# A change to a kernel

A Trainium2 kernel in raw Bass. Each change is traced through the code before it is run; then its result is given, and at the end why.

## The inputs

From the reference program:

~~~python
D_MODEL = 1024
BATCH = 1
SEQ = 1024
DEPTH = 2
GRID_W = 64
CTX_LEN = 256
NORM_EPS = 1e-6
ROPE_BASE = 10000.0
Q_BLOCK = 128
MLA_HEADS = 6
MLA_Q_RANK = 256
MLA_KV_RANK = 128
MLA_NOPE = 64
MLA_ROPE = 32
MLA_V = 64
MLA_WIDTH = MLA_HEADS * MLA_V
MLA_SCALE = (MLA_NOPE + MLA_ROPE) ** -0.5
SWA_HEADS = 6
SWA_KV_HEADS = 2
SWA_REP = SWA_HEADS // SWA_KV_HEADS
SWA_HEAD_DIM = 64
SWA_WINDOW = 128
SWA_WIDTH = SWA_HEADS * SWA_HEAD_DIM
SWA_SCALE = SWA_HEAD_DIM ** -0.5
CONV_CH = 256
CONV_K = 3
MIX_WIDTH = MLA_WIDTH + SWA_WIDTH + CONV_CH
IN_SPLITS = (MLA_Q_RANK, MLA_KV_RANK, MLA_ROPE, SWA_WIDTH, SWA_KV_HEADS * SWA_HEAD_DIM, SWA_KV_HEADS * SWA_HEAD_DIM, CONV_CH, CONV_CH, CONV_CH)
IN_WIDTH = sum(IN_SPLITS)
N_EXPERTS = 16
EXPERT_FF = 512
EC_CAPACITY_FACTOR = 2
N_MOD = 6
DEPTH_2 = 1
CHUNK = 64
PLE_DIM = 256
ROPE_THETA = 10000.0
GLA_HEADS = 4
GLA_WIDTH = D_MODEL // 2
GLA_DK = GLA_WIDTH // 2 // GLA_HEADS
GLA_DV = GLA_WIDTH // GLA_HEADS
GLA_GATE_RANK = 16
def setup_inputs(seed=0):
    out = dict(first_inputs(seed))
    for name, value in second_inputs(seed + 1).items():
        if name != "x":
            out[name + "_2"] = value
    return out
def setup_inputs(seed=0):
    import zlib
    import numpy as np
    out = dict(_drawn_inputs(seed))
    spreads = {}
    factors = {'norm1_g': 4.116,
     'mla_q_norm_g': 8.0,
     'mla_kv_norm_g': 8.0,
     'swa_sink': 8.0,
     'norm2_g': 4.761,
     'b_a_2': 2.957,
     'lam_q2_2': 8.0,
     'lam_k2_2': 8.0,
     'norm_ple_2': 3.056}
    for name, (base, spread) in spreads.items():
        noise = np.random.default_rng([zlib.crc32(name.encode()), seed]).standard_normal(out[name].shape)
        drawn = base * np.exp(spread * noise) if base else spread * noise
        out[name] = __import__('jax').numpy.asarray(drawn.astype(out[name].dtype))
    for name, factor in factors.items():
        out[name] = (out[name] * factor).astype(out[name].dtype)
    return out
~~~

## The kernel

This version passes the check below. Parts that the changes do not touch are left out, as marked.

~~~python
from contextlib import ExitStack, contextmanager
import math
import numpy as np
import concourse.bass as bass
from concourse import mybir
F32 = mybir.dt.float32
F32R = mybir.dt.float32r
BF16 = mybir.dt.bfloat16
U32 = mybir.dt.uint32
I32 = mybir.dt.int32
ALU = mybir.AluOpType
ACT = mybir.ActivationFunctionType
AX = mybir.AxisListType
P = 128
D = 1024
KD = D // P
NCTX, NLAT = 256, 1024
NT = NCTX + NLAT
TT = NT // P
CT = NCTX // P
EPS = 1e-6
LAYERS = 2
NE, FF = 16, 512
CAP_L, CAP_C = 2 * NLAT // NE, 2 * NCTX // NE
SLOTS = CAP_L + CAP_C
MLA_H, MLA_SCALE = 6, 96 ** -0.5
SWA_H, SWA_SCALE = 6, 64 ** -0.5
GRID_W = 64
ALL = [(0, NCTX), (NCTX, 512), (NCTX + 512, 512)]
LAT = ALL[1:]
XT0 = 0
HT0 = XT0 + KD * NT
PR0 = HT0 + KD * NT
FREE0 = PR0 + 15 * NT
ARENA = 50000
SEL0 = ARENA - 160
def sl(i, n=1):
    return bass.ds(i, n)
def flat(ap):
    return ap.rearrange("p a n -> p (a n)")
class Links:
    def __init__(self, eng, sem):
        self.eng, self.sem, self.n, self.base = eng, sem, 0, 0
    def __call__(self, ins):
        self.n += 1
        ins.then_inc(self.sem, 1)
        self.eng.wait_ge(self.sem, self.base + self.n)
class Kernel:
    def __init__(self, nc, ctx, aps, columns):
# ... lines 50 to 55 left out
        ctx.enter_context(nc.sbuf_tensor("arena", [P, ARENA], F32))
        self.psum = ctx.enter_context(nc.psum_tensor("psum", [P, 8 * 512], F32))
        self.bank = [self.psum[:, 512 * b:512 * (b + 1)] for b in range(8)]
        self.pools = [[ctx.enter_context(nc.semaphore(f"stage{k}_{i}")) for i in range(44)] for k in range(2)]
        self.swdge = [[ctx.enter_context(nc.semaphore(f"rows{l}_{i}")) for i in range(7)] for l in range(LAYERS)]
        self.turn = 0
        def const(name, shape, dt=F32):
# ... lines 63 to 68 stand in the diff
        self.cond_e = const("cond_e", [P, 2 * KD])
        self.mods = const("mods", [P, LAYERS * 6 * KD, 2])
        self.dec, self.blast = const("dec", [P, 2 * 16]), const("blast", [P, 2 * 16])
        self.lam, self.dgain = const("lam", [P, 4]), const("dgain", [P, 4])
        self.negsink = const("negsink", [P, 6 * LAYERS])
# ... lines 74 to 97 left out
    def part(self, off, *shape):
# ... lines 99 to 102 left out
        mine, before = self.pools[self.turn % 2], self.pools[(self.turn + 1) % 2]
# ... lines 104 to 107 left out
                def _(pool):
                    pool.sem_clear(range(before[0].num, before[-1].num + 1))
# ... lines 110 to 116 left out
def linear(k, M, KT, chunks, w_tile, rhs, evac, engines, wide=P, wring=FREE0, before=None, more=None):
    C = len(chunks)
    ring = k.at(wring, 2, KT * wide)
    with k.stage() as (block, sem):
        loaded, full, free = sem(2), sem(2 * C), sem(2 * C)
        own = {"act": sem(), "dve": sem()}
        pre = sem()
        if more:
            more(block, sem)
        @block.sync
        def _(sp):
            if before:
                before(sp, pre)
            def body(i, first, js=(0, 1)):
                for j in js:
                    if not first:
                        sp.wait_ge(full[j * C + C - 1], i)
                    sp.dma_start(ring[:, j, :], w_tile(2 * i + j)).then_inc(loaded[j], 16)
            halves(sp, M, body)
# ... lines 136 to 149 left out
        def drain(eng, name):
            link = Links(eng, own[name])
            def body(i, first, js=(0, 1)):
                n0 = link.n
# ... lines 154 to 168 left out
            def _(act):
                drain(act, "act")
        if "dve" in engines:
            @block.vector
            def _(dve):
                drain(dve, "dve")
# ... lines 175 to 188 left out
class Modulation:
    GROUPS, SLOTS, G = 12, 4, 4
# ... lines 191 to 195 left out
        self.loaded, self.made, self.taken, self.turned, self.own = sem(self.SLOTS), sem(), sem(), sem(), sem()
    def groups(self, eng, body, start=0):
        loop(eng, self.GROUPS // self.SLOTS, lambda i, first: [body(i, j, first) for j in range(self.SLOTS)])
    def load(self, sp, which="all"):
# ... lines 200 to 204 left out
        if which in ("first", "all"):
            for j in range(self.SLOTS):
                body(0, j, True)
        if which in ("rest", "all"):
# ... lines 209 to 232 left out
    def take(self, act):
        def body(i, j, first):
# ... lines 235 to 238 left out
            act.activation(self.rows[0:2, j % 2, :], self.k.bank[self.banks[j % 2]][0:2, :], ACT.Copy).then_inc(self.taken, 1)
# ... lines 240 to 242 left out
        link = Links(dve, self.own)
# ... lines 244 to 249 left out
        for which, name in ((0, "norm1_g"), (1, "norm2_g")):
# ... lines 251 to 254 left out
def setup(k):
    a = k.a
    x, e = k.cond, k.cond_e
    with k.stage() as (block, sem):
        ld, cl, ex, ld2, xin, cond_set = [sem() for _ in range(6)]
        m = Modulation(k, 0, sem, PR0, (0, 1), 2)
        @block.sync
        def _(sp):
            sp.dma_start(x[:, :], a["cond"]).then_inc(ld2, 16)
            sp.dma_start(k.ident[:, :], a["ident"]).then_inc(ld, 16)
            m.load(sp, "first")
            sp.dma_start(k.vec[:, :], a["vec"]).then_inc(ld, 16)
            sp.dma_start(k.bmask[:, :], a["band_mask"]).then_inc(ld, 16)
            m.load(sp, "rest")
            sp.dma_start(k.at(XT0, KD, NT), a["x"]).then_inc(xin, 16)
            sp.wait_ge(xin, 16)
        @block.tensor
        def _(pe):
            pe.wait_ge(cond_set, 1)
            pe.wait_ge(ld, 48)
            m.multiply(pe)
        @block.scalar
        def _(act):
            act.wait_ge(ld2, 16)
            act.activation(e[:, :], x[:, :], ACT.Exp, scale=-1.0).then_inc(ex, 1)
            m.take(act)
        @block.vector
        def _(dve):
            link = Links(dve, cl)
            dve.wait_ge(ex, 1)
            link(dve.tensor_scalar(e[:, :], e[:, :], 1.0, None, ALU.add))
# ... lines 286 to 291 stand in the diff
def to_features(k, src, tiles, t0, out, stage_at, engines=("act", "dve")):
    rows = k.at(stage_at, 2, D)
    srcv = src.rearrange("(t p) n -> t p n", p=P)
    with k.stage() as (block, sem):
        loaded, full, free = sem(2), sem(4), sem(4)
        @block.sync
        def _(sp):
            def body(i, first):
                for j in range(2):
                    if not first:
                        sp.wait_ge(full[2 * j + 1], i)
                    sp.dma_start(rows[:, j, :], tile_of(srcv, 2 * i + j)).then_inc(loaded[j], 16)
            loop(sp, tiles // 2, body)
        @block.tensor
        def _(pe):
            def body(i, first):
                for j in range(2):
                    pe.wait_ge(loaded[j], 16 * i + 16)
                    for q in range(2):
# ... lines 311 to 313 left out
                        for f in range(4):
                            c0 = (4 * q + f) * P
# ... lines 316 to 328 left out
            def _(act):
                drain(act, (0,))
        @block.vector
        def _(dve):
            drain(dve, (1,) if engines[0] == "act" else (0, 1))
def copy(eng, out, in_):
    if "Scalar" in type(eng).__name__:
        return eng.activation(out, in_, ACT.Copy)
    return eng.tensor_copy(out, in_)
class Norm:
    def __init__(self, k, sem, src, dst, KT, chunks, gain, shift, at_, width=D, each=False, parts=None,
# ... lines 340 to 348 left out
        self.squared, self.summed, self.own, self.biased, self.rooted, self.scaled = [sem() for _ in range(6)]
        self.hi_set, self.even_set, self.odd_set, self.shifted = [sem() for _ in range(4)]
    def act(self, act):
# ... lines 352 to 360 left out
        def finish(c):
            t0, n, kts = work[c]
            for s, kt in enumerate(kts, upto[c]):
                x = dst[:, kt, t0:t0 + n]
                if self.parts:
                    act.wait_ge(self.scaled, s + 1)
                    out = self.parts[0](kt, t0, n)
                    act.activation(out, x, ACT.Identity, bias=self.shift(kt, t0) if self.shift else 0.0).then_inc(self.hi_set, 1)
# ... lines 369 to 401 left out
        link = Links(dve, self.own)
# ... lines 403 to 427 left out
        self.src, self.KT, self.chunks, self.parts = src, KT, chunks, parts
# ... lines 429 to 451 left out
def norm(k, src, dst, KT, chunks, gain, shift, at_=FREE0, width=D, each=False):
# ... lines 453 to 457 left out
def split_linear(k, M, KT, chunks, w_tile, x, evac, engines, wring, make=None, before=None, more=None, whi=None, wide=P):
    C, W = len(chunks), KT * wide
# ... lines 460 to 472 left out
    with k.stage() as (block, sem):
        loaded, full, free = sem(2), sem(2 * C), sem(2 * C)
        w_hi, w_lo, pre = sem(), sem(), sem()
        own = {"act": sem(), "dve": sem()}
        m = make(sem) if make else None
        if more:
            more(block, sem)
# ... lines 480 to 482 left out
        def _(sp):
            def body(i, first, last, js):
                for j in js:
                    if not first:
                        sp.wait_ge(full[j * C + C - 1], i)
                    sp.dma_start(raw[:, j, :], w_tile(2 * i + j)).then_inc(loaded[j], 16)
                if first and before:
                    before(sp, pre)
            walk(sp, body)
# ... lines 492 to 512 left out
        def drain(eng, name, split):
# ... lines 514 to 517 left out
            def body(i, first, last, js):
                n0 = link.n
# ... lines 520 to 535 left out
        def _(act):
            def split(i, j):
                act.wait_ge(loaded[j], 16 * i + 16)
                act.activation(hi[:, j, :], raw[:, j, :], ACT.Copy).then_inc(w_hi, 1)
            drain(act, "act", split)
        @block.vector
        def _(dve):
            def split(i, j):
                dve.wait_ge(w_hi, 2 * i + j + 1)
                dve.tensor_tensor(lo[:, j, :], raw[:, j, :], hi[:, j, :].bitcast(F32), ALU.subtract).then_inc(w_lo, 1)
# ... lines 546 to 556 stand in the diff
    tmpm = k.at(TAB0 + 4 * NLAT + P + 1024, NLAT)
    turned = [SK, SQ, SQ + 1, SQ + 2]
    seq = ([(0, NCTX)] if with_ctx else []) + [(NCTX, NLAT)]
    taps = lambda tap, f: k.vec[:, k.v["conv_w"] + l * 6 + tap * 2 + f:k.v["conv_w"] + l * 6 + tap * 2 + f + 1]
    with k.stage() as (block, sem):
        ld, swapped, used, tfull, tfree, own, own2, z, y = [sem() for _ in range(9)]
        @block.sync
        def _(sp):
            for dst, src in ((cos, "swa_cos"), (sin, "swa_sin"), (mcos, "mla_cos"), (msin, "mla_sin"), (swap, "swap32")):
                sp.dma_start(dst, k.a[src]).then_inc(ld, 16)
        @block.tensor
        def _(pe):
# ... lines 569 to 573 left out
            for g in range(3):
                pe.wait_ge(used, g + 1)
                for t in range(4 * g, min(4 * g + 4, NT // P)):
                    mm = pe.transpose(k.bank[g][:, (t % 4) * P:(t % 4) * P + P], PR[:, SVT, t * P:(t + 1) * P], k.ident[:, :])
                mm.then_inc(tfull, 1)
        @block.scalar
        def _(act):
# ... lines 581 to 590 stand in the diff
            for f in range(2):
                pool.wait_ge(y, f + 1)
                t0 = seq[0][0]
                pool.tensor_tensor(MIX[:, 6 + f, t0:NT], PR[:, CU + f, t0:NT], PR[:, CB + f, t0:NT], ALU.mult)
        @block.vector
        def _(dve):
# ... lines 597 to 611 left out
            for f in range(2):
                dve.wait_ge(z, 2)
                for n, (t0, ln) in enumerate(seq):
                    zz, yy = PR[:, CC + f, :], PR[:, CU + f, :]
                    link(dve.tensor_scalar(yy[:, t0:t0 + ln], zz[:, t0:t0 + ln], taps(1, f), None, ALU.mult))
                    link(dve.scalar_tensor_tensor(yy[:, t0 + 1:t0 + ln], zz[:, t0:t0 + ln - 1], taps(0, f),
                                                  yy[:, t0 + 1:t0 + ln], ALU.mult, ALU.add))
                    ins = dve.scalar_tensor_tensor(yy[:, t0:t0 + ln - 1], zz[:, t0 + 1:t0 + ln], taps(2, f),
                                                   yy[:, t0:t0 + ln - 1], ALU.mult, ALU.add)
                    if n == len(seq) - 1:
# ... lines 622 to 639 stand in the diff
            wide = (wide + 511) // 512 * 512
        cols.append(wide)
# ... lines 642 to 649 stand in the diff
                if n_it > 2:
                    with eng.Fori(1, n_it - 1) as i:
                        body(eng, i, False, False)
                if n_it > 1:
                    body(eng, n_it - 1, False, True)
            return run
        @block.gpsimd
        def _(pool):
            def body(pool, i, first, last):
# ... lines 659 to 664 stand in the diff
            return (i + (1 if s >= B else 0), (s // H) % 2, s % H)
        @block.tensor
        def _(pe):
            def scores(s, i, part):
# ... lines 669 to 698 stand in the diff
                        if g:
# ... lines 700 to 741 stand in the diff
            def exps(s, i):
                it, j, h = tile_and_head(s, i)
                act.wait_ge(nb_set, B * i + s + 1)
# ... lines 745 to 756 stand in the diff
                        act.wait_ge(pt_full, G * (B * i + s) + g + 1)
                        if not (first and s < 2):
                            act.wait_ge(pv_done, B * i + s - 1)
# ... lines 760 to 768 stand in the diff
            link = Links(dve, own)
            def part_max(s, i, part):
                it, j, h = tile_and_head(s, i)
                dve.wait_ge(s_full, NC * (B * i + s) + part + 1)
                c0, n = 1536 * (s % 2) + cols[part], chunks[part][0]
# ... lines 774 to 777 left out
                if NC > 1:
                    link(dve.reduce_max(mx[:, j, h:h + 1], pm[:, s % 2, 0:NC], AX.X))
                if sink is None:
                    ins = dve.tensor_scalar(nb[:, j, h:h + 1], mx[:, j, h:h + 1], -scale, None, ALU.mult)
# ... lines 782 to 804 stand in the diff
                    for g in G_DVE:
                        k0, kn = groups[g]
                        dve.wait_ge(pt_full, G * (B * i + s) + g + 1)
                        if g == 0 and not (first and s < 2):
# ... lines 809 to 846 stand in the diff
    qs = lambda h, q: q[64 * (h % 2):64 * (h % 2) + 64, (h // 2) * P:(h // 2) * P + P]
    row = lambda h: slice(64 * (h % 2), 64 * (h % 2) + 64)
    def masked(pe, to, mask):
        pe.matmul(to, idb, mask, start=False, stop=True, skip_group_check=True)
    def run(n_it, tok, band, nk, chunks, v):
        def load(pool, i, j, q, kk):
            qv = q.rearrange("p (a b) -> p a b", b=P)
# ... lines 854 to 865 stand in the diff
        return pe.matmul(to[:, NCTX:NCTX + P], idb, prev, start=False, stop=True, skip_group_check=True)
    def part1(pe, to, q, kk, h, i, j):
# ... lines 868 to 879 stand in the diff
        c0 = NCTX + (P if j == 0 else 0)
# ... lines 881 to 895 stand in the diff
    def tables(sp, pre):
        sp.dma_start(cos, k.a["mla_cos"]).then_inc(pre, 16)
        sp.dma_start(sin, k.a["mla_sin"]).then_inc(pre, 16)
    def evac_q(eng, m, t0, n, bank, link, free, pre):
        if t0 < NCTX:
            copy(eng, pick(QT, m, t0, n, slice(0, 96)), bank[0:96, 0:n]).then_inc(free, 1)
# ... lines 902 to 910 left out
        eng.tensor_tensor(rot, rot, tmp[64:96, c, :], ALU.add).then_inc(free, 1)
    linear(k, 6, 2, chunks, lambda m: tile_of(k.a["w_uq"][l], m), lambda kt, t0, n: PR[:, CQ + kt, t0:t0 + n],
           evac_q, ["act", "dve", "dve"] if with_ctx else ["dve", "dve"], before=tables)
    def evac_k(eng, m, t0, n, bank, link, free, pre):
# ... lines 915 to 921 stand in the diff
        def _(sp):
            sp.dma_start(w, k.a["w_uv"][l]).then_inc(ld, 16)
        @block.tensor
        def _(pe):
            pe.wait_ge(ld, 16)
            for t in range(NT // P):
                if t >= 8:
                    pe.wait_ge(out_a, 1 + (t - 8) // 2) if t % 2 == 0 else pe.wait_ge(out_v, 1)
                pe.matmul(k.bank[t % 8][:, 0:384], PR[:, CKV, t * P:(t + 1) * P], w, start=True, stop=True).then_inc(full, 1)
        def drain(eng, odd, out):
            for h in range(odd, 6, 2):
# ... lines 933 to 939 stand in the diff
        @block.vector
# ... lines 941 to 947 stand in the diff
            return pool.tensor_copy(q[0:96, :].rearrange("p (a b) -> p a b", b=P), QT[0:96, :, sl(tok(i, j), P)])
        def part(c0, n):
            return n, lambda pe, to, q, kk, h, i, j: pe.matmul(
# ... lines 951 to 958 stand in the diff
def mixed(k, l, with_ctx):
    XT, MIX = k.at(XT0, KD, NT), k.at(HT0, KD, NT)
    def parked(sp, pre):
        sp.dma_start(XT, k.parked).then_inc(pre, 16)
    chunks = ALL if with_ctx else LAT
    parts = token_parts(k, PR0, HT0)
    residual(k, KD, KD, chunks, lambda m: tile_of(k.a["w_o"][l], m), parts, lambda m, t0: mod(k, l, 2, m, t0), parked,
             make=lambda sem: Parts(k, sem, MIX, KD, chunks, parts))
# ... lines 967 to 970 left out
def residual(k, M, KT, chunks, w_tile, rhs, gate, before=None, wring=FREE0, make=None):
    XT = k.at(XT0, KD, NT)
    def evac(eng, m, t0, n, bank, link, free, pre):
# ... lines 974 to 977 left out
        if g is None:
            eng.tensor_tensor(x, bank[:, 0:n], x, ALU.add).then_inc(free, 1)
        else:
            eng.scalar_tensor_tensor(x, bank[:, 0:n], g, x, ALU.mult, ALU.add).then_inc(free, 1)
# ... lines 982 to 988 left out
def norm_and_park(k, parts, XT, chunks, gain, shift, at_, banks):
    made = {}
    def make(sem):
        made["parked"] = sem()
        made["norm"] = Norm(k, sem, XT, XT, KD, chunks, gain, shift, at_, parts=parts, parked=made["parked"], banks=banks)
# ... lines 994 to 999 left out
def first_half(k, l):
    with_ctx = l < LAYERS - 1
    XT, HT, PR = k.at(XT0, KD, NT), k.at(HT0, KD, NT), k.at(PR0, 15, NT)
# ... lines 1003 to 1005 left out
    def evac(m0):
        def put(eng, m, t0, n, bank, link, free, pre):
            copy(eng, pick(PR, m0 + m, t0, n), bank[:, 0:n]).then_inc(free, 1)
# ... lines 1009 to 1013 left out
    def clear_sums(block, sem):
        zeroed, set_ = k.swdge[l][6], sem()
        @block.gpsimd
        def _(pool):
            pool.memset(zeros, 0.0).then_inc(set_, 1)
            pool.wait_ge(set_, 1)
            t = acc.shape[0] // P
            pool.dma_start(acc.rearrange("(t p) n -> p t n", p=P),
                           zeros.rearrange("p (a n) -> p a n", a=1).to_broadcast([P, t, D])).then_inc(zeroed, 16)
            pool.wait_ge(zeroed, 16)
    split_linear(k, 11, KD, rest, lambda m: tile_of(k.a["w_in"][l], m + 4), parts, evac(4), ["dve", "act", "dve"], FREE0,
                 more=clear_sums)
# ... lines 1026 to 1039 left out
def route(k, l, with_ctx):
    HT = k.at(HT0, KD, NT)
    rows, rw = k.at(PR0, 2, D), k.at(PR0 + 2 * D, KD * NE)
    o = PR0 + 2 * D + KD * NE
    sm, st = k.at(o, NT // P, NE), k.at(o + 160, 2, 16)
# ... lines 1045 to 1053 left out
    with k.stage() as (block, sem):
        ld, full, free, sent = sem(), sem(4), sem(4), sem(2)
        m1 = Modulation(k, l + 1, sem, PR0 + 5000, (2, 3), 1) if l + 1 < LAYERS else None
        lg, sub, ex, aff, afft, top, picked, back, own = [sem() for _ in range(9)]
# ... lines 1058 to 1071 left out
        def _(pe):
# ... lines 1073 to 1086 left out
            for t in tiles:
                b = 7 if t < CT else 5 + (t - CT) // 4
                c0 = (t if t < CT else (t - CT) % 4) * P
# ... lines 1090 to 1109 left out
        def _(act):
            out_rows(act, 0)
            act.wait_ge(sub, 1)
            act.activation(sm[:, tiles[0]:, :], sm[:, tiles[0]:, :], ACT.Exp).then_inc(ex, 1)
            if m1:
                m1.take(act)
        @block.vector
        def _(dve):
# ... lines 1118 to 1122 left out
            wide = lambda v: v.rearrange("p (t a) -> p t a", a=1).to_broadcast([P, n, NE])
# ... lines 1124 to 1152 left out
def experts(k, l, with_ctx):
    ring = k.at(HT0, 2, 12 * 1024)
    o = HT0 + 24 * 1024
    W = SLOTS if with_ctx else CAP_L
# ... lines 1157 to 1166 left out
    groups = [(g, min(per, KD - g)) for g in range(0, KD, per)]
# ... lines 1168 to 1177 left out
    with k.stage() as (block, sem):
# ... lines 1179 to 1243 left out
        def _(pe):
            def transposes(e, i, j, steady):
# ... lines 1246 to 1248 left out
                for g, (k0, kn) in enumerate(groups):
# ... lines 1250 to 1254 left out
                    for kt in range(k0, k0 + kn):
                        c0 = (kt - k0) * W
# ... lines 1257 to 1306 left out
        def _(act):
            take_x(act, 0, 0, GA, x_act)
            def body(i, first, last):
                for j in range(2):
# ... lines 1311 to 1322 left out
                    for h in range(2):
                        act.wait_ge(y_full, YF * e + h + (2 if with_ctx else 1))
                        act.activation(ys[:, j, 512 * h:512 * h + 512], k.bank[5 + h][:, :], ACT.Copy,
                                       scale=aslot[:, j:j + 1]).then_inc(y_act, 1)
# ... lines 1327 to 1347 left out
def combine(k, l, with_ctx):
    XT = k.at(XT0, KD, NT)
# ... lines 1350 to 1359 left out
def second_half(k, l, gain):
    with_ctx = l < LAYERS - 1
    XT, HT = k.at(XT0, KD, NT), k.at(HT0, KD, NT)
# ... lines 1363 to 1366 left out
GH, GC = 4, 64
NCH = NLAT // GC
LT = NLAT // P
DH, DSCALE = 4, 64 ** -0.5
LAM_INIT = 0.8 - 0.6 * math.exp(0.0)
FFT = 22
GQ, GK, GA, GV, GG, DQ, DK, DV = 0, 2, 4, 5, 9, 13, 17, 21
NPROJ = 25
# ... lines 1375 to 1377 left out
def project2(k):
    XT, HT, PR = k.at(XT0, KD, NT), k.at(HT0, KD, NT), k.at(PR0, NPROJ, NLAT)
# ... lines 1380 to 1386 left out
def decays(k):
    PR = k.at(PR0, NPROJ, NLAT)
# ... lines 1389 to 1391 left out
        ld, zf, zs, ab, ex, ln, own, ebs, kds, kde = [sem() for _ in range(10)]
        q, kk = PR[:, GQ:GQ + 2, :], PR[:, GK:GK + 2, :]
        @block.sync
        def _(sp):
            sp.dma_start(wa[0:16, :], k.a["w_a_up_2"]).then_inc(ld, 16)
            sp.dma_start(keep, k.a["chunk_keep"]).then_inc(ld, 16)
        @block.tensor
        def _(pe):
            pe.wait_ge(ld, 32)
            for f in range(2):
                for c in range(2):
                    pe.matmul(k.bank[2 * f + c][:, :], wa[0:16, f * P:(f + 1) * P], PR[0:16, GA, 512 * c:512 * c + 512],
                              start=True, stop=True).then_inc(zf, 1)
# ... lines 1405 to 1450 left out
def linear_attention(k):
    PR, MIX = k.at(PR0, NPROJ, NLAT), k.at(HT0, KD, NT)
    kd, qb, kb = k.at(XT0, 2, NLAT), k.at(XT0 + 3 * 2048, 2, NLAT), k.at(XT0 + 4 * 2048, 2, NLAT)
    V = k.at(XT0 + 2048, LT, 512)
    S = k.at(PR0 + GV * NLAT, 2, NCH, P)
# ... lines 1456 to 1458 left out
    row = lambda h: slice(64 * (h % 2), 64 * (h % 2) + 64)
    with k.stage() as (block, sem):
        ld, vt, vt_a, vt_d, s_ready, af, aset, ofull, oout, dsf, own, zer = [sem() for _ in range(12)]
        @block.sync
        def _(sp):
            sp.dma_start(keepf, k.a["fwd_keep"]).then_inc(ld, 16)
            sp.dma_start(keepb, k.a["bwd_keep"]).then_inc(ld, 16)
# ... lines 1466 to 1518 left out
        def _(act):
            for t in range(LT):
                act.wait_ge(vt, t + 1)
                act.activation(V[:, t, :], k.bank[t % 2][:, :], ACT.Copy).then_inc(vt_a, 1)
            for t in range(LT):
                act.wait_ge(ofull, t + 1)
                for r in range(2):
                    ins = act.activation(MIX[:, r:4:2, NCTX + t * P:NCTX + (t + 1) * P],
                                         k.bank[4 + 2 * (t % 2) + r][:, 0:2 * P].rearrange("p (a b) -> p a b", b=P), ACT.Copy)
                ins.then_inc(oout, 1)
# ... lines 1529 to 1560 left out
def rotary2(k):
    PR = k.at(PR0, NPROJ, NLAT)
# ... lines 1563 to 1572 left out
        ld, own, red, trig, swapped, used, le, ls = [sem() for _ in range(8)]
        @block.sync
        def _(sp):
            sp.dma_start(pos.bitcast(I32), k.a["positions_2"].to_broadcast([P, NLAT])).then_inc(ld, 16)
            sp.dma_start(swap, k.a["swap32"]).then_inc(ld, 16)
            sp.dma_start(inv, k.a["rot_2"]).then_inc(ld, 16)
        @block.tensor
        def _(pe):
            pe.wait_ge(ld, 48)
            for s in range(2 * DH):
                for c in range(2):
                    b = (2 * s + c) % 8
                    if s >= 4:
                        pe.wait_ge(used, 2 * s + c - 7)
                    pe.matmul(k.bank[b][:, :], swap, PR[:, DQ + s, 512 * c:512 * c + 512],
                              start=True, stop=True).then_inc(swapped, 1)
        @block.scalar
        def _(act):
            act.wait_ge(ls, 1)
            act.activation(lam[:, 0:2], lam[:, 0:2], ACT.Exp).then_inc(le, 1)
            act.wait_ge(red, 1)
            act.activation(sn, sn, ACT.Sin, scale=inv[:, 1:2]).then_inc(trig, 1)
            act.activation(cs, cs, ACT.Sin).then_inc(trig, 1)
# ... lines 1596 to 1632 left out
    PR, MIX = k.at(PR0, NPROJ, NLAT), k.at(HT0, KD, NT)
    V = k.at(XT0, LT, 512)
    pr = k.at(XT0 + 4096, 2, 2, NLAT)
# ... lines 1636 to 1641 left out
        ld, vt, vt_a, s_full, nbs, ps, own, w1, w2, tfull, t_a, t_d, of, oo, fs, rec = [sem() for _ in range(16)]
        @block.sync
        def _(sp):
            sp.dma_start(cmask, k.a["chunk_mask"]).then_inc(ld, 16)
# ... lines 1646 to 1721 left out
        def _(pool):
            for n, (h, i) in enumerate(units):
                p1 = pr[:, n % 2, 1, 0:(i + 1) * P]
                pool.wait_ge(fs, n + 1)
                pool.tensor_scalar(p1, p1, st[:, n % 2, 1, 3:4], None, ALU.mult).then_inc(w1, 1)
# ... lines 1727 to 1755 left out
    PR, MIX = k.at(PR0, NPROJ, NLAT), k.at(HT0, KD, NT)
# ... lines 1757 to 1759 left out
        def _(act):
            for h in range(GH):
                act.activation(PR[:, GG + h, :], PR[:, GG + h, :], ACT.Silu).then_inc(g, 1)
        @block.vector
        def _(dve):
            for h in range(GH):
                dve.wait_ge(g, h + 1)
                o = MIX[:, h, NCTX:NT]
                dve.tensor_tensor(o, o, PR[:, GG + h, :], ALU.mult)
def feed_up(k, gain):
    XT, H = k.at(XT0, KD, NT), k.at(PR0, FFT, NLAT)
# ... lines 1771 to 1776 left out
    bias = lambda m: k.vec[:, sl(k.v["conv_b_2"] + m)]
# ... lines 1778 to 1783 left out
        loaded, full, free, conv, gel, own = sem(2), sem(4), sem(4), sem(), sem(), sem()
# ... lines 1785 to 1788 left out
        def _(sp):
            def body(i, first, last):
                for j in range(2):
                    if not first:
                        sp.wait_ge(full[2 * j + 1], i)
                    sp.dma_start(raw[:, j, :], tile_of(k.a["w_up_2"], 2 * i + j)).then_inc(loaded[j], 16)
                if first:
                    sp.dma_start(k.parked[:, :, NCTX:NT], XT[:, :, NCTX:NT]).then_inc(parked, 16)
                    sp.wait_ge(parked, 16)
            pairs(sp, body)
# ... lines 1799 to 1869 left out
    XT, HT, PR, MIX = k.at(XT0, KD, NT), k.at(HT0, KD, NT), k.at(PR0, NPROJ, NLAT), k.at(HT0, KD, NT)
# ... lines 1871 to 1888 left out
    H = k.at(PR0, FFT, NLAT)
    residual(k, KD, FFT, LAT, lambda m: tile_of(k.a["w_down_2"], m), lambda kt, t0, n: H[:, kt, t0 - NCTX:t0 - NCTX + n],
             None, parked, wring=PR0 + FFT * NLAT)
    G, PP = k.at(PR0, KD, NLAT), k.at(PR0 + KD * NLAT, 2, NLAT)
# ... lines 1893 to 1912 left out
        def _(sp):
            sp.dma_start(k.a["out"], latent(XT)).then_inc(out, 16)
            sp.wait_ge(out, 16)
# ... lines 1916 to 1932 left out
    cols = (span(256) + (span(384, 32) + span(384, 32) + kr + kr[16:] + kr[:16]) + span(800) + span(928)
            + span(0) + span(128) + q(0) + q(3) + q(1) + q(4) + q(2) + q(5)
            + span(1056) + span(1184) + span(1312) + span(1440) + span(1568) + span(1696))
# ... lines 1936 to 1970 left out
    row = lambda v: np.broadcast_to(v.reshape(1, -1), (P, v.size))
# ... lines 1972 to 1980 left out
    off, at = {}, 0
# ... lines 1982 to 1996 left out
    cols = span(0, 512) + 8 * span(1536, 16) + span(512, 1024) + span(1552, 1536)
# ... lines 1998 to 2041 left out
~~~

## The check

Each version is built for the chip and then run in the instruction-level simulator with its race detector on. The run must end, and the outputs must be finite and agree with the reference within bounds. A version can fail by a data race, a semaphore race, a deadlock, NaN or inf, wrong values, a read of memory that it has not written, or a refusal by the build. The simulator fills memory that was never written with NaN and refuses most reads of bytes that still belong to an earlier tile.

## Change 1, to the kernel above

~~~diff
--- before.py
+++ after.py
@@ -63,6 +63,7 @@
             return ctx.enter_context(nc.sbuf_tensor(name, shape, dt))
         self.ident = const("ident", [P, P])
         self.ones = const("ones", [P, P])
+        self.sink_values = const("sink_values", [P, P])
         self.vec = const("vec", [P, aps["vec"].shape[1]])
         self.bmask = const("bmask", [P, 3 * P], BF16)
         self.cond = const("cond", [P, 2 * KD])
@@ -286,6 +287,8 @@
             link(dve.reciprocal(e[:, :], e[:, :]))
             dve.tensor_tensor(x[:, :], x[:, :], e[:, :], ALU.mult).then_inc(cond_set, 1)
             dve.memset(k.ones[:, :], 1.0)
+            dve.memset(k.sink_values[:, 0:64], 0.0)
+            dve.memset(k.sink_values[:, 64:P], 1.0)
             dve.wait_ge(ld, 48)
             dve.tensor_scalar(k.negsink[:, :], k.vec[:, k.v["sink"]:k.v["sink"] + 6 * LAYERS], -1.0, None, ALU.mult)
             m.finish(dve)
@@ -546,11 +549,11 @@
             drain(dve, "dve", split)
 CKV, KR, SK, SVT, CQ, SQ, CB, CC, CU = 0, 1, 2, 3, 4, 6, 9, 11, 13
 SV0 = FREE0
-TAB0 = SV0 + NT
+TAB0 = SV0 + 2 * NT
 def prepare(k, l, with_ctx):
     PR = k.at(PR0, 15, NT)
     MIX = k.at(HT0, KD, NT)
-    SV = k.at(SV0, NT // P, P)
+    SV = k.at(SV0, NT // P * 2, P)
     cos, sin = k.at(TAB0, NLAT), k.at(TAB0 + NLAT, NLAT)
     mcos, msin = k.at(TAB0 + 2 * NLAT, NLAT), k.at(TAB0 + 3 * NLAT, NLAT)
     swap, tmp = k.at(TAB0 + 4 * NLAT, P), k.at(TAB0 + 4 * NLAT + P, 2, 512)
@@ -581,10 +584,10 @@
             for g in range(3):
                 act.wait_ge(tfull, g + 1)
                 n = min(4, NT // P - 4 * g)
-                act.activation(SV[:, 4 * g:4 * g + n, :], k.bank[g][:, 0:n * P].rearrange("p (a b) -> p a b", b=P), ACT.Copy)
+                act.activation(SV[:, 8 * g:8 * g + 2 * n, 0:64], k.bank[g][:, 0:n * P].rearrange("p (a b) -> p a b", b=64), ACT.Copy)
         @block.gpsimd
         def _(pool):
-            link = Links(pool, own2)
+            pool.memset(SV[:, :, 64:P], 1.0)
             for f in range(2):
                 t0 = seq[0][0]
                 pool.tensor_tensor(PR[:, CC + f, t0:NT], PR[:, CC + f, t0:NT], PR[:, CU + f, t0:NT], ALU.mult).then_inc(z, 1)
@@ -622,18 +625,20 @@
                         ins.then_inc(y, 1)
 def attention(k, n_it, scale, nk, qcols, kcols, load_q, chunks, v, out, sink=None, at_=TAB0):
     H, B = 6, 12
+    nt = nk + (sink is not None)
     q = k.at(at_, 2, qcols)
     kk = k.at(at_ + 2 * qcols, 2, max(kcols, 1))
     o0 = at_ + 2 * qcols + 2 * max(kcols, 1)
-    pr, pt = k.at(o0, 2, nk * P), k.at(o0 + 2 * nk * P, 2, nk, P)
-    o1 = o0 + 4 * nk * P
-    osb, mx, nb, sm, es = k.at(o1, 384), k.at(o1 + 384, 2, 8), k.at(o1 + 400, 2, 8), k.at(o1 + 416, 2, 8), k.at(o1 + 432, 8)
-    pm = k.at(o1 + 440, 2, 4)
-    groups = [(g, min(4, nk - g)) for g in range(0, nk, 4)]
+    pr, pt = k.at(o0, 2, nt * P), k.at(o0 + 2 * nt * P, 2, nt, P)
+    o1 = o0 + 4 * nt * P
+    mx, nb, pm, rec = k.at(o1, 2, 8), k.at(o1 + 16, 2, 8), k.at(o1 + 32, 2, 4), k.at(o1 + 40, P)
+    groups = [(g, min(4, nt - g)) for g in range(0, nt, 4)]
     G = len(groups)
     G_ACT = [G - 1] if G > 1 else []
     G_DVE = [g for g in range(G) if g not in G_ACT]
     NC = len(chunks)
+    obanks = [k.bank[7], k.bank[2]] if nk * P <= 1024 else [k.bank[7]]
+    O = len(obanks)
     cols, wide = [], 0
     for n, _ in chunks:
         if wide // 512 != (wide + n - 1) // 512:
@@ -642,8 +647,7 @@
         wide += n
     assert wide == nk * P <= 1536
     with k.stage() as (block, sem):
-        (q_in, s_full, nb_set, p_set, pt_full, pt_act, pt_dve, pv_done, o_out, ot_full, ot_out,
-         own, own_act, es_in, es_set) = [sem() for _ in range(15)]
+        q_in, s_full, nb_set, p_set, pt_full, pt_act, pt_dve, pv_done, o_out, own = [sem() for _ in range(10)]
         def steps(body):
             def run(eng):
                 body(eng, 0, True, n_it == 1)
@@ -659,6 +663,8 @@
                 for j in range(2):
                     if not first:
                         pool.wait_ge(s_full, NC * (B * (i - 1) + H * j + H))
+                        if kcols:
+                            pool.wait_ge(pv_done, B * (i - 1) + H * j + H)
                     load_q(pool, i, j, q[:, j, :], kk[:, j, :]).then_inc(q_in, 1)
             steps(body)(pool)
         def tile_and_head(s, i):
@@ -669,30 +675,29 @@
                 it, j, h = tile_and_head(s, i)
                 if part == 0 and h == 0:
                     pe.wait_ge(q_in, 2 * it + j + 1)
-                c0 = cols[part]
-                base = 1536 * (s % 2)
+                c0 = 1536 * (s % 2) + cols[part]
                 n, product = chunks[part]
-                mm = product(pe, k.psum[:, base + c0:base + c0 + n], q[:, j, :], kk[:, j, :], h, it, j)
-                mm.then_inc(s_full, 1)
+                product(pe, k.psum[:, c0:c0 + n], q[:, j, :], kk[:, j, :], h, it, j).then_inc(s_full, 1)
             for s in range(2):
-                for part in range(len(chunks)):
+                for part in range(NC):
                     scores(s, 0, part)
             def taken_out(s, i, g):
                 if g in G_DVE:
                     pe.wait_ge(pt_dve, len(G_DVE) * (B * i + s) + G_DVE.index(g) + 1)
                 else:
                     pe.wait_ge(pt_act, B * i + s + 1)
-            def products(s, i, g):
+            def products(s, i, g, first):
                 j, h = s // H, s % H
+                if g == 0 and not (first and s < O):
+                    pe.wait_ge(o_out, B * i + s - O + 1)
                 k0, kn = groups[g]
                 for t in range(k0, k0 + kn):
-                    mm = pe.matmul(k.bank[7][:, h * 64:h * 64 + 64], pt[:, s % 2, t, :], v(t, h, i, j),
-                                   start=(t == 0), stop=(t == nk - 1))
+                    values = v(t, h, j, kk[:, j, :]) if t < nk else k.sink_values[:, :]
+                    mm = pe.matmul(obanks[s % O][:, 0:P], values, pt[:, s % 2, t, :], start=(t == 0), stop=(t == nt - 1))
                 if g == G - 1:
                     mm.then_inc(pv_done, 1)
             def body(pe, i, first, last):
                 for s in range(B):
-                    j, h = s // H, s % H
                     pe.wait_ge(p_set, B * i + s + 1)
                     ahead = not (last and s + 2 >= B)
                     for g, (k0, kn) in enumerate(groups):
@@ -700,42 +705,23 @@
                             taken_out(s, i, g - 1)
                         elif not (first and s == 0):
                             taken_out(s - 1, i, G - 1)
-                        if g == 0 and h == 2 and not (first and j == 0):
-                            pe.wait_ge(ot_out, 2 * i + j)
                         for t in range(k0, k0 + kn):
                             mm = pe.transpose(k.bank[6][:, (t - k0) * P:(t - k0 + 1) * P],
                                               pr[:, s % 2, t * P:(t + 1) * P], k.ident[:, :])
                         mm.then_inc(pt_full, 1)
-                        if ahead and g < len(chunks):
+                        if ahead and g < NC:
                             scores(s + 2, i, g)
                         if g:
-                            if g == 1 and h == 0 and not (first and j == 0):
-                                pe.wait_ge(o_out, 2 * i + j)
-                            products(s, i, g - 1)
+                            products(s, i, g - 1, first)
                         elif s:
-                            if G == 1 and h == 1 and not (first and j == 0):
-                                pe.wait_ge(o_out, 2 * i + j)
-                            products(s - 1, i, G - 1)
+                            products(s - 1, i, G - 1, first)
                         elif not first:
-                            products(B - 1, i - 1, G - 1)
-                    if ahead:
-                        for part in range(G, len(chunks)):
-                            scores(s + 2, i, part)
-                    if s == 1 + H * j and not (first and j == 0):
-                        outputs_back(2 * i + j)
+                            products(B - 1, i - 1, G - 1, False)
+                    for part in range(G, NC if ahead else 0):
+                        scores(s + 2, i, part)
                 if last:
                     taken_out(B - 1, i, G - 1)
-                    products(B - 1, i, G - 1)
-                    outputs_back(2 * i + 2, 0)
-            def outputs_back(n, more=2):
-                pe.wait_ge(o_out, n)
-                if G - 1 in G_DVE:
-                    pe.wait_ge(pt_dve, len(G_DVE) * (H * n + more))
-                else:
-                    pe.wait_ge(pt_act, H * n + more)
-                for t in range(3):
-                    mm = pe.transpose(k.bank[6][:, t * P:(t + 1) * P], osb[:, t * P:(t + 1) * P], k.ident[:, :])
-                mm.then_inc(ot_full, 1)
+                    products(B - 1, i, G - 1, first)
             steps(body)(pe)
         @block.scalar
         def _(act):
@@ -745,12 +731,13 @@
                 if not (s < 2 and isinstance(i, int) and i == 0):
                     act.wait_ge(pt_full, G * (B * i + s - 1))
                 base = 1536 * (s % 2)
-                act.activation(pr[:, s % 2, :], k.psum[:, base:base + wide], ACT.Exp, bias=nb[:, j, h:h + 1], scale=scale,
-                               accum_out=sm[:, j, h:h + 1]).then_inc(p_set, 1)
+                ins = act.activation(pr[:, s % 2, 0:wide], k.psum[:, base:base + wide], ACT.Exp, bias=nb[:, j, h:h + 1], scale=scale)
+                if sink is not None:
+                    ins = act.activation(pr[:, s % 2, wide:wide + 1], sink[:, h:h + 1], ACT.Exp, bias=nb[:, j, h:h + 1], scale=-1.0)
+                ins.then_inc(p_set, 1)
             exps(0, 0)
             def body(act, i, first, last):
                 for s in range(B):
-                    j = s // H
                     if not (last and s == B - 1):
                         exps(s + 1, i)
                     for g in G_ACT:
@@ -760,9 +747,6 @@
                         k0, kn = groups[g]
                         act.activation(pt[:, s % 2, k0:k0 + kn, :],
                                        k.bank[6][:, 0:kn * P].rearrange("p (a b) -> p a b", b=P), ACT.Copy).then_inc(pt_act, 1)
-                    if sink is not None and s % H == H - 1:
-                        act.wait_ge(es_in, 2 * i + j + 1)
-                        act.activation(es[:, 0:6], es[:, 0:6], ACT.Exp).then_inc(es_set, 1)
             steps(body)(act)
         @block.vector
         def _(dve):
@@ -782,23 +766,22 @@
                 else:
                     ins = dve.tensor_scalar(nb[:, j, h:h + 1], mx[:, j, h:h + 1], -scale, sink[:, h:h + 1], ALU.mult, ALU.min)
                 ins.then_inc(nb_set, 1)
+            def outputs(s, i):
+                dve.wait_ge(pv_done, B * i + s + 1)
+                o = obanks[s % O]
+                link(dve.reciprocal(rec[0:64, :], o[64:P, 0:P]))
+                dve.tensor_tensor(out(i, s // H, s % H), o[0:64, 0:P], rec[0:64, :], ALU.mult).then_inc(o_out, 1)
+            if sink is not None:
+                link(dve.memset(pr[:, :, wide + 1:], 0.0))
             for part in range(NC):
                 part_max(0, 0, part)
             for part in range(NC - 1):
                 part_max(1, 0, part)
             lead = link.n
-            def outputs(n, steps_done, j):
-                dve.wait_ge(pv_done, steps_done)
-                if not (isinstance(n, int) and n == 1):
-                    dve.wait_ge(ot_full, n - 1)
-                r = sm[:, j, 0:6].rearrange("p (h a) -> p h a", a=1).to_broadcast([P, 6, 64])
-                dve.tensor_tensor(osb.rearrange("p (h d) -> p h d", d=64),
-                                  k.bank[7][:, 0:384].rearrange("p (h d) -> p h d", d=64), r, ALU.mult).then_inc(o_out, 1)
             def body(dve, i, first, last):
                 n0 = link.n
-                link.base = 0 if first else i * body.steps + lead - n0
+                link.base = 0 if first else i * body.steps + lead - 1 - n0
                 for s in range(B):
-                    j, h = s // H, s % H
                     if not (last and s == B - 1):
                         part_max(s + 1, i, NC - 1)
                     ahead = list(range(NC - 1)) if not (last and s + 2 >= B) else []
@@ -809,38 +792,23 @@
                             dve.wait_ge(pv_done, B * i + s - 1)
                         dve.tensor_copy(pt[:, s % 2, k0:k0 + kn, :],
                                         k.bank[6][:, 0:kn * P].rearrange("p (a b) -> p a b", b=P)).then_inc(pt_dve, 1)
-                        if g == 0 and h == 0 and not (first and j == 0):
-                            outputs(2 * i + j, B * i + s, 1 - j)
+                        if g == 0 and s:
+                            outputs(s - 1, i)
+                        elif g == 0 and not first:
+                            outputs(B - 1, i - 1)
                         if ahead:
                             part_max(s + 2, i, ahead.pop(0))
                     for part in ahead:
                         part_max(s + 2, i, part)
-                    if s == 1 + H * j and not (first and j == 0):
-                        back(2 * i + j, i, j)
-                    if h == H - 1:
-                        if sink is not None:
-                            dve.wait_ge(p_set, B * i + s + 1)
-                            dve.wait_ge(nb_set, B * i + s + 1)
-                            dve.tensor_tensor(es[:, 0:6], nb[:, j, 0:6], sink, ALU.subtract).then_inc(es_in, 1)
-                            dve.wait_ge(es_set, 2 * i + j + 1)
-                            link(dve.tensor_tensor(sm[:, j, 0:6], sm[:, j, 0:6], es[:, 0:6], ALU.add))
-                        else:
-                            dve.wait_ge(p_set, B * i + s + 1)
-                        link(dve.reciprocal(sm[:, j, 0:6], sm[:, j, 0:6]))
-                if last:
-                    outputs(2 * i + 2, B * i + B, 1)
-                    back(2 * i + 2, i, 2)
                 if first:
-                    body.steps = link.n - n0
+                    body.steps = link.n - n0 + 1
                 elif not isinstance(i, int):
                     link.n = n0
-            def back(n, i, j):
-                dve.wait_ge(ot_full, n)
-                it, jj = (i, 0) if j == 1 else ((i - 1, 1) if j == 0 else (i, 1))
-                dve.tensor_copy(out(it, jj), k.bank[6][:, 0:384].rearrange("p (a b) -> p a b", b=P)).then_inc(ot_out, 1)
+                if last:
+                    outputs(B - 1, i)
             steps(body)(dve)
 def window_attention(k, l, with_ctx):
-    PR, MIX, SV = k.at(PR0, 15, NT), k.at(HT0, KD, NT), k.at(SV0, NT // P, P)
+    PR, MIX, SV = k.at(PR0, 15, NT), k.at(HT0, KD, NT), k.at(SV0, NT // P * 2, P)
     sink = k.negsink[:, 6 * l:6 * l + 6]
     prev, nxt, idb = (k.bmask[:, n * P:(n + 1) * P] for n in range(3))
     NB = NLAT // P
@@ -854,12 +822,21 @@
             ins = pool.tensor_copy(qv, PR[:, SQ:SQ + 3, sl(tok(i, j), P)])
             if band:
                 b0, bn = band(i, j)
-                ins = pool.tensor_copy(kk[:, 0:bn], PR[:, SK, sl(b0, bn)])
+                pool.tensor_copy(kk[:, 0:bn], PR[:, SK, sl(b0, bn)])
+                ins = pool.tensor_copy(kk[:, BV:BV + 2 * bn], flat(SV[:, sl(b0 // P * 2, bn // P * 2), :]) if isinstance(b0, int)
+                                       else flat(SV[:, sl(2 * band_tile(i, j), bn // P * 2), :]))
             return ins
-        attention(k, n_it, SWA_SCALE, nk, 3 * P, 3 * P, load, chunks, v,
-                  lambda i, j: MIX[:, 3:6, sl(tok(i, j), P)], sink=sink)
+        def out(i, j, h):
+            return flat(MIX[row(h), 3 + h // 2:4 + h // 2, sl(tok(i, j), P)])
+        attention(k, n_it, SWA_SCALE, nk, 3 * P, BV + 6 * P if band else 0, load, chunks, v, out, sink=sink)
     ctx_keys = lambda h: PR[row(h), SK, 0:NCTX]
-    sv = lambda t, h: SV[:, t, 64 * (h % 2):64 * (h % 2) + 64]
+    ctx_values = lambda t, h: SV[:, 2 * t + h % 2, :]
+    BV = 3 * P
+    def values(t, h, j, kk):
+        if t < CT:
+            return ctx_values(t, h)
+        c0 = BV + (2 * (t - CT) + h % 2) * P
+        return kk[:, c0:c0 + P]
     def part0(pe, to, q, kk, h, i, j):
         pe.matmul(to[:, 0:NCTX], qs(h, q), ctx_keys(h), start=True, stop=True)
         pe.matmul(to[:, NCTX:512], qs(h, q), kk[row(h), 0:2 * P], start=True, stop=False, skip_group_check=True)
@@ -868,12 +845,9 @@
         pe.matmul(to[:, 0:P], qs(h, q), kk[row(h), 2 * P:3 * P], start=True, stop=False, skip_group_check=True)
         return pe.matmul(to[:, 0:P], idb, nxt, start=False, stop=True, skip_group_check=True)
     block = lambda i, j: 2 * i + j + 1
-    def v_mid(t, h, i, j):
-        if t < CT:
-            return sv(t, h)
-        return flat(SV[:, sl(block(i, j) - 1 + t, 1), 64 * (h % 2):64 * (h % 2) + 64]) if not isinstance(i, int) else sv(block(i, j) - 1 + t, h)
+    band_tile = lambda i, j: CT + block(i, j) - 1
     run((NB - 2) // 2, lambda i, j: NCTX + P * block(i, j), lambda i, j: (NCTX + P * (block(i, j) - 1), 3 * P), 5,
-        [(512, part0), (P, part1)], v_mid)
+        [(512, part0), (P, part1)], values)
     def edge(pe, to, q, kk, h, i, j):
         pe.matmul(to[:, 0:NCTX], qs(h, q), ctx_keys(h), start=True, stop=True)
         pe.matmul(to[:, NCTX:512], qs(h, q), kk[row(h), 0:2 * P], start=True, stop=False, skip_group_check=True)
@@ -881,15 +855,15 @@
         return pe.matmul(to[:, c0:c0 + P], idb, nxt if j == 0 else prev, start=False, stop=True, skip_group_check=True)
     first_key = lambda j: CT + (0 if j == 0 else NB - 2)
     run(1, lambda i, j: NCTX + (0 if j == 0 else NLAT - P), lambda i, j: (P * first_key(j), 2 * P), 4,
-        [(512, edge)], lambda t, h, i, j: sv(t if t < CT else first_key(j) + t - CT, h))
+        [(512, edge)], values)
     if with_ctx:
         def ctx_part(pe, to, q, kk, h, i, j):
             return pe.matmul(to, qs(h, q), ctx_keys(h), start=True, stop=True)
-        run(1, lambda i, j: P * j, None, CT, [(NCTX, ctx_part)], lambda t, h, i, j: sv(t, h))
+        run(1, lambda i, j: P * j, None, CT, [(NCTX, ctx_part)], values)
 KT0, V0 = PR0 + 6 * NT, PR0 + 12 * NT
 def latent_projections(k, l, with_ctx):
     PR = k.at(PR0, 15, NT)
-    QT, KT, V = k.at(XT0, 6, NT), k.at(KT0, 6, NT), k.at(V0, NT // P, 384)
+    QT, KT, V = k.at(XT0, 6, NT), k.at(KT0, 6, NT), k.at(V0, NT // P * 6, P)
     cos, sin = k.at(FREE0 + 512, NLAT), k.at(FREE0 + 512 + NLAT, NLAT)
     tmp = k.at(FREE0 + 512 + 2 * NLAT, 2, 512)
     chunks = ALL if with_ctx else LAT
@@ -915,7 +889,7 @@
         copy(eng, pick(KT, m, t0, n, slice(0, 64)), bank[0:64, 0:n]).then_inc(free, 1)
     linear(k, 6, 1, ALL, lambda m: tile_of(k.a["w_uk"][l], m), lambda kt, t0, n: PR[:, CKV, t0:t0 + n],
            evac_k, ["act", "dve", "act"], wide=64)
-    w = k.at(FREE0, 384)
+    w = k.at(V0 + 6 * NT, 384)
     with k.stage() as (block, sem):
         ld, full, out_a, out_v = sem(), sem(), sem(), sem()
         @block.sync
@@ -933,7 +907,10 @@
                 copy(eng, KT[64:96, h, :], PR[64:96, KR, :])
             for t in range(odd, NT // P, 2):
                 eng.wait_ge(full, t + 1)
-                copy(eng, V[:, t, :], k.bank[t % 8][:, 0:384]).then_inc(out, 1)
+                copy(eng, V[:, 6 * t:6 * t + 6, 0:64], k.bank[t % 8][:, 0:384].rearrange("p (a b) -> p a b", b=64)).then_inc(out, 1)
+        @block.gpsimd
+        def _(pool):
+            pool.memset(V[:, :, 64:P], 1.0)
         @block.scalar
         def _(act):
             drain(act, 0, out_a)
@@ -941,7 +918,7 @@
         def _(dve):
             drain(dve, 1, out_v)
 def latent_attention(k, l, with_ctx):
-    QT, KT, V, MIX = k.at(XT0, 6, NT), k.at(KT0, 6, NT), k.at(V0, NT // P, 384), k.at(HT0, KD, NT)
+    QT, KT, V, MIX = k.at(XT0, 6, NT), k.at(KT0, 6, NT), k.at(V0, NT // P * 6, P), k.at(HT0, KD, NT)
     def run(n_it, t0, keys):
         tok = lambda i, j: t0 + P * (2 * i + j)
         def load(pool, i, j, q, kk):
@@ -951,8 +928,8 @@
                 to, q[0:96, h * P:(h + 1) * P], KT[0:96, h, c0:c0 + n], start=True, stop=True)
         attention(k, n_it, MLA_SCALE, keys // P, 6 * P, 0, load,
                   [part(c0, min(512, keys - c0)) for c0 in range(0, keys, 512)],
-                  lambda t, h, i, j: V[:, t, h * 64:(h + 1) * 64],
-                  lambda i, j: MIX[:, 0:3, sl(tok(i, j), P)], at_=FREE0)
+                  lambda t, h, j, kk: V[:, 6 * t + h, :],
+                  lambda i, j, h: flat(MIX[64 * (h % 2):64 * (h % 2) + 64, h // 2:h // 2 + 1, sl(tok(i, j), P)]), at_=PR0)
     run(NLAT // P // 2, NCTX, NT)
     if with_ctx:
         run(1, 0, NCTX)
~~~

### Trace

1. The hunks in order.
 - Constant `sink_values` [128,128] is added.
 - `setup`: two VectorE memsets fill it (0 in columns 0:64, 1 in 64:128).
 - `prepare`: `SV` becomes 20 tiles of 128 columns and `TAB0` moves by NT. ScalarE fills columns 0:64 and Pool memsets 64:128; Pool's `link` goes.
 - `attention`: `nt`, new offsets and `obanks` (bank 7, or 7 and 2). Semaphores `ot_full`, `ot_out`, `own_act`, `es_in`, `es_set` go. Pool gains a `pv_done` wait. Products become transposed, with values stationary. Exps gain a sink column. DVE gains `outputs` per step and new link arithmetic.
 - `window_attention`: value tiles are copied into `kk`, and output is per head.
 - `latent_projections`: `V` becomes 60 tiles of 128, `w` moves, and Pool memsets.
 - `latent_attention`: new `V` view and output, with `at_=PR0`.

2. `sink_values`. Who writes it before the first read? `dve.memset(k.sink_values[:, 0:64], 0.0)` and the second memset cover all 128 columns in the setup stage. Attention is a later stage, and DVE runs `negsink` and `m.finish(dve)` after them. Size is 512 bytes per partition; the full constant total cannot be formed because `vec`'s width is not printed. Growth is small.

3. Arena. PR0 = 2·8·1280 = 20480, and FREE0 = SV0 = 20480+19200 = 39680. `SV` takes 2560, so TAB0 = 42240. In `prepare`, `tmpm` starts at 42240+4096+128+1024 = 47488 and ends at 48512, below SEL0 = 49840.
 Window attention: q takes 768 and kk 2·1152 = 2304, so o0 = 45312. With nt = 6, pr and pt take 1536 each, so o1 = 48384. `rec` ends at 48384+40+128 = 48552, which fits.
 Latent attention: from PR0, q takes 1536, kk 2, and pr and pt 2560 each. o1 is at offset 6658 and the end at 6826, below KT0's offset 7680.

4. Does `V` cover live data? V0 is slot 12 and V has length 7680, so it ends at PR0+18·1280 = 43520. It covers conv slots 12 to 14, whose result already went to MIX, and FREE0 up to 43520, which held rotary tables and weight rings of finished stages. `w = k.at(V0 + 6 * NT, 384)` starts at 43520, exactly past V, and ends at 43904. The stage reads CKV (slot 0) and KR (slot 1), outside V. Attention at PR0 overwrites slots 0 to 5 only after those projections. The window stage needs SK and SQ, and SQ is in slots 6 to 8, which KT overwrites, so it must already have run. No collision.

5. Pool's `V[:, :, 64:P]` against the copies to `V[:, 6*t:6*t+6, 0:64]`: the bytes are disjoint. `SV` likewise; groups g = 0,1,2 write tiles 0..7, 8..15 and 16..19, all 20. Readers are in later stages. Pool's remaining printed body in `prepare` uses no `link`, so no name is lost.

6. Value layout. An SVT tile transposed is [tokens, two heads × 64]; `b=64` gives tile 2t+head, and `ctx_values` reads `SV[:, 2 * t + h % 2, :]`. For the band, `kk[:, BV:BV+2*bn]` has 768 columns for bn = 384; the source is `bn // P * 2` = 6 tiles × 128 = 768. For the edge it is 4 tiles, 512. In the band run, `b0//P*2` for integer b0 equals 2·band_tile. `BV` and `band_tile` are bound before the first call of `run`. The last read is t = 4, h odd: c0 = 384+5·128 = 1024, ending at 1152 = kcols.

7. Is `kk` overwritten under products? Pool now waits `pv_done >= B*(i-1)+H*j+H`. For i = 1, j = 0 that is 6, and steps 0..5 read that half. Could this deadlock? PE wants that load at step 10 of i = 0; step 5's products issue at step 6. For j = 1 it is 12: products of step 11 issue in step 0 of i = 1, while the load is wanted at step 4. It closes. The three Pool copies of a band or edge load write distinct ranges, and `q_in` is on the last; each core takes instructions in order, so the last one's completion on all cores covers the earlier ones.

8. Product shape: the stationary operand is [128 keys, 128], the moving operand `pt` [128 keys, 128 queries], so the output is [128,128] with rows 0:64 P·V and rows 64:128 the sum repeated. It uses 128 of 512 columns in one bank. `start` on t = 0 and `stop` on nt-1 form one group at a time per bank.

9. Bank clash? Scores use 0..wide and 1536..1536+wide. Window wide = 640 gives banks 0,1 and 3,4; bank 2 is free and bank 6 takes transposes. Latent wide = 1280 > 1024, so O = 1 with bank 7 only.

10. The `o_out` count. For O = 1, `products(s,0)` waits for B·i+s, meaning outputs through s-1. DVE issues `outputs(s-1)` after step s's g = 0 copy; it waits for `pv_done` B·i+s, raised by `products(s-1, G-1)` at PE's g = 0 of step s, before PE reaches `products(s,0)` at g = 1. No cycle. For O = 2, step s waits for s-1, meaning outputs through s-2, issued in step s-1. G = 1 (context, nt = 3): products(s-1) at step s needs o_out s-2, and `outputs(s-3)` is in DVE step s-2. The last products (s = 11) need 10, and outputs(9) is in step 10. Every case closes.

11. `pt` and `pr` reuse. `pt` writers wait for `pv_done` B·i+s-1, so products of s-2 are done. Exps wait for `pt_full` G·(B·i+s-1) with the new G: edge 2 (nt = 5), band 2, context 1, latent 3. Groups of at most 4 tiles fit bank 6.

12. Sink column. `negsink` with scale -1 and bias `nb` gives exp(sink - max), since nb = min(-scale·mx, -sink). It writes column `wide`; `pr[:, :, wide + 1:]` is zeroed under a link wait before DVE can raise `nb_set`, on which ACT, then `p_set`, then PE depend. The transposed tile has row 0 = exp and the other rows 0, so `sink_values` adds it only to rows 64:128. `p_set` sits on the second activation; the Trainium skill's PSUM page calls the ScalarE queue strict FIFO, so the first precedes it.

13. Links. First body: 11 `outputs` links; later bodies have 12. `body.steps` = F+1. Before body i the true count is lead+F+(i-1)(F+1) = lead+i·steps-1, which is `base + n0`. The Fori body resets `link.n` where `i` is not an int; the last body's extra output follows that code with the right base. Correct.

14. Operands. `reciprocal(rec[0:64], o[64:P])` reads PSUM at partition 64 and writes SBUF at 0; the multiply has one PSUM input and one SBUF input, within the PSUM page's limit of one. The read after write on `rec` is linked. Is the next write of `rec` safe against the previous multiply? Usually part_max links lie between. At the tail with O = 2, outputs(10) and outputs(11) have only the `pv_done` wait. This is write-after-read on one in-order engine; the VectorE page warns of stale reads after writes, not this direction, and the earlier op consumes its inputs ahead of the later one's output. A small residue remains.

15. Output place: `MIX[row(h), 3 + h // 2, ...]` matches the old transposed layout, where 128-column tile t held heads 2t and 2t+1. The i-1 output at s = 0 matches `B - 1`.

16. Removed waits (`ot_out`, `es_set`, `ot_full`) went with their producers. The riskiest new access is PE writing an output bank that DVE still reads; `pe.wait_ge(o_out, B * i + s - O + 1)` closes it. No fault was found; the forecast is a pass, with slight doubt over step 14.

Verdict before the run: it passes the check (chance of passing: 82 in 100).

### Result

The version failed with a data race.

~~~text
RaceCondition: Single-core race (core 0)
WRITE(words20480_0_50) without proper synchronization with prior op READ(words20480_0_50) which is DVE instruction #407, but this WRITE is only synchronized with DVE instructions through #406.
Prior Instruction I-3638 : DVE TensorTensor wait:S[stage0_9]>=143 out=[dt.float32@words10240_2_451_set+661504:[[10240, 64], [1, 128]]] in=[dt.float32@psum_set+1024:[[4096, 64], [1, 128]], dt.float32@words20480_0_50_set+27944:[[29520, 64], [1, 128]]] op=AluOpType.mult  update:S[stage0_8]++1
Current Instruction I-3643 : DVE Reciprocal wait:S[stage0_7]>=35 out=[dt.float32@words20480_0_50_set+27944:[[29520, 64], [1, 128]]] in=[dt.float32@psum_set+265728:[[4096, 64], [1, 128]]]  update:S[stage0_9]++1
~~~

## Trying a fix

Step 14 found this. The `DVE Reciprocal` waiting for `pv_done` 35 is `outputs(10, 2)`; instruction #407 is the multiply of `outputs(9, 2)`, still reading `rec`, one pair before step 14's. The next reciprocal must wait for that multiply; `o_out` already counts it.

~~~diff
--- before.py
+++ after.py
@@ -772,4 +772,5 @@
                 link(dve.reciprocal(rec[0:64, :], o[64:P, 0:P]))
                 dve.tensor_tensor(out(i, s // H, s % H), o[0:64, 0:P], rec[0:64, :], ALU.mult).then_inc(o_out, 1)
+                dve.wait_ge(o_out, B * i + s + 1)
             if sink is not None:
                 link(dve.memset(pr[:, :, wide + 1:], 0.0))
~~~

Outputs run in step order, so the multiply of step s brings `o_out` to exactly `B * i + s + 1`. VectorE waits only for its own earlier instruction, so no cycle can form, and every later write of `rec` is ordered, the last two outputs included. Link counts and space do not change. The remaining risk is a fault in the edge, context or latent runs, which the stop in the band run left unchecked. Chance of passing: 86 in 100.

The patched version passed the check.

The run confirms that the wait on `o_out` closes the reported pair and that the runs after it pass the check; it was not run on a chip. The patch cures the fault. It orders more than the fault needs, since VectorE work that never touches `rec` now follows the multiply's completion; a wait before the reciprocal, for `B * i + s`, would order less. "Still reading `rec`" overstates: the message reports missing order.

## Why change 1 failed

The rule, from the message: an overwrite on DVE needs a wait or an explicit drain covering the earlier read. Before the change, `outputs` rewrote `osb` only after `dve.wait_ge(ot_full, n - 1)`. The new `rec` got no such wait of its own, and between `outputs(9, 2)` and `outputs(10, 2)` no other wait covers the read.

Harm on the chip is not expected for this pair. The Trainium skill's VectorE page models an instruction whose PSUM input starts in another quadrant than the last PSUM read as held until every earlier Vector instruction has finished. The reciprocal reads from partition 64, the `pt` copy before it from partition 0.

The trace in hindsight. Step 14 is the false step. It reached the place and then dismissed it because "the earlier op consumes its inputs ahead of the later one's output". That is issue order on one engine taken as completion order.

The printed code decided the ordering. Step 10 had already found that O = 2 makes products wait only for outputs through s-2. Carried over to `rec`, this shows that `pv_done` does not order the multiply of s-1. Walking the last trip then shows that the look-ahead `part_max` calls after `outputs(9, 2)` in step 10 and the `part_max` call at the head of step 11 are skipped, so no link wait stands in for it.

Step 16, which ranked the bank reuse as the riskiest access and reported no fault, falls with it. The counts in steps 10 and 13 hold on recounting, and the patched version leaves them as they are.

To carry over. When a change adds a single scratch buffer rewritten each step on one engine, find for every rewrite the wait that covers the previous reader. Include the last trip, where look-ahead work and its link waits disappear, and each bank count O.
